# A change to a kernel

A Trainium2 kernel in Tile. Each change is traced through the code before it is run; then its result is given, and at the end why.

## The inputs

From the reference program:

~~~python
D_MODEL = 1024
BATCH = 1
SEQ = 512
DEPTH = 1
HEAD_DIM = 64
N_HEADS_MOBA = 8
N_HEADS_SB = 8
WIDTH_MOBA = N_HEADS_MOBA * HEAD_DIM
WIDTH_SB = N_HEADS_SB * HEAD_DIM
MOBA_BLOCK = 256
MOBA_TOPK = 3
MOBA_Q_CHUNK = 16
SB_Q_BLOCK = 128
REL_BUCKETS = 32
REL_MAX_DIST = 128
NORM_EPS = 1e-6
NEG_INF = -1e30
PROJ_SPLITS = [WIDTH_MOBA] * 4 + [WIDTH_SB] * 4 + [D_MODEL] * 2
IN_WIDTH = sum(PROJ_SPLITS)
SPLIT_POINTS = [int(c) for c in np.cumsum(PROJ_SPLITS)[:-1]]
kernel_name = "hybrid_moba_stickbreaking_block"
_drawn_inputs = setup_inputs
def setup_inputs(seed: int = 0) -> dict:
    key = jax.random.key(seed)
    ks = jax.random.split(key, 10)
    f32 = jnp.float32
    x = jax.random.normal(ks[0], (BATCH, SEQ, D_MODEL), f32)
    norm_w = 1.0 + 0.02 * jax.random.normal(ks[1], (DEPTH, D_MODEL), f32)
    w_in = jax.random.normal(ks[2], (DEPTH, D_MODEL, IN_WIDTH), f32) * D_MODEL ** -0.5
    merge_gate_b = 0.01 * jax.random.normal(ks[3], (DEPTH, 2 * D_MODEL), f32)
    q_norm_w = 1.0 + 0.02 * jax.random.normal(ks[4], (DEPTH, HEAD_DIM), f32)
    k_norm_w = 1.0 + 0.02 * jax.random.normal(ks[5], (DEPTH, HEAD_DIM), f32)
    rel_bias = 0.2 * jax.random.normal(ks[6], (N_HEADS_MOBA, REL_BUCKETS), f32)
    w_up_moba = jax.random.normal(ks[7], (DEPTH, WIDTH_MOBA, D_MODEL), f32) * WIDTH_MOBA ** -0.5
    w_up_sb = jax.random.normal(ks[8], (DEPTH, WIDTH_SB, D_MODEL), f32) * WIDTH_SB ** -0.5
    w_out = jax.random.normal(ks[9], (DEPTH, D_MODEL, D_MODEL), f32) * D_MODEL ** -0.5
    return {"x": x, "norm_w": norm_w, "w_in": w_in, "merge_gate_b": merge_gate_b,
            "q_norm_w": q_norm_w, "k_norm_w": k_norm_w, "rel_bias": rel_bias,
            "w_up_moba": w_up_moba, "w_up_sb": w_up_sb, "w_out": w_out}
def setup_inputs(seed=0):
    import zlib
    import numpy as np
    out = dict(_drawn_inputs(seed))
    spreads = {}
    factors = {'norm_w': 7.659,
     'merge_gate_b': 42.633,
     'q_norm_w': 8.0,
     'k_norm_w': 8.0,
     'rel_bias': 6.823}
    for name, (base, spread) in spreads.items():
        noise = np.random.default_rng([zlib.crc32(name.encode()), seed]).standard_normal(out[name].shape)
        drawn = base * np.exp(spread * noise) if base else spread * noise
        out[name] = __import__('jax').numpy.asarray(drawn.astype(out[name].dtype))
    for name, factor in factors.items():
        out[name] = (out[name] * factor).astype(out[name].dtype)
    return out
~~~

## The kernel

This version passes the check below.

~~~python
from contextlib import ExitStack, nullcontext
import numpy as np
import concourse.bass as bass
import concourse.tile as tile
from concourse import mybir
from concourse._compat import with_exitstack
F32 = mybir.dt.float32
F32R = mybir.dt.float32r
BF16 = mybir.dt.bfloat16
AF = mybir.ActivationFunctionType
ALU = mybir.AluOpType
AX = mybir.AxisListType
P = 128
S = 512
HS = S // 2
D = 1024
KT = D // P
NT = S // P
H = 8
HD = 64
BUCKETS = 32
MAX_DIST = 128
EPS = 1e-6
BIG = 1e30
TW = S + P
SM = 32
WARM = 9
BLK = [0, 4, 7, 9, 10]
PQ = BLK[-1] * 32
TERMS = {"T1": ("11", "12"), "T2": ("22", "T1"), "T3": ("22", "12"), "T4": ("21", "T2")}
BLOCKS = [b + h for b in ("11", "21", "12", "22") for h in "ab"]
OUT = [b + h for b in ("11", "21", "T2", "T1", "T3", "22", "T4") for h in "ab"]
SUMS = {(4, 1): ("T1a",), (5, 1): ("T1b",), (6, 1): ("T2a",)}
Y_SUMS = {0: ("T2b",), 2: ("T3a", "T3b"), 5: ("T4a", "T4b")}
FRONT = ("g:0", "g:1", "g:2", "g:3", "g:4", "g:5", "g:6")
FILLS = ("q:0", "k:0", "za:0", "",
         "q:1", "k:1", "za:1", "",
         "q:2", "k:2", "za:2", "",
         "q:3", "k:3", "za:3", "",
         "zb:0", "g:7", "zb:1", "g:8",
         "g:9", "zb:2", "up:0", "g:10",
         "g:11", "zb:3", "up:1", "g:12",
         "g:13", "up:2", "up:3", "g:14",
         "", "", "g:15")
@with_exitstack
def hybrid_layer(ctx: ExitStack, tc: tile.TileContext, x, xT, w, rel, out):
    nc = tc.nc
    V, A, G, T = nc.vector, nc.scalar, nc.gpsimd, nc.tensor
    PSUM = bass.MemoryType.PSUM
    cp = ctx.enter_context(tc.tile_pool(name="cp", bufs=1))
    wp = ctx.enter_context(tc.tile_pool(name="wp", bufs=3))
    xp = ctx.enter_context(tc.tile_pool(name="xp", bufs=8))
    vp = ctx.enter_context(tc.tile_pool(name="vp", bufs=8))
    gp = ctx.enter_context(tc.tile_pool(name="gp", bufs=30))
    tp = ctx.enter_context(tc.tile_pool(name="tp", bufs=4))
    dp = ctx.enter_context(tc.tile_pool(name="dp", bufs=1, space=bass.MemoryType.DRAM))
    pp = ctx.enter_context(tc.tile_pool(name="pp", bufs=2, space=PSUM))
    BANKS = {"pj": 2, "s": 6}
    def bank(tag, name):
        return pp.tile([P, S], F32, tag=tag, bufs=BANKS[tag], name=name)
    def slot(name, dt=F32):
        return gp.tile([P, S], dt, tag="g", name=name)
    x0 = cp.tile([P, SM + S], F32, name="x0")
    raw0 = wp.tile([P, 1024], F32, tag="wr", bufs=3, name="wr0")
    nc.sync.dma_start(x0[:, :SM + P], xT[:, :SM + P])
    nc.scalar.dma_start(raw0[:, :S], w[0][:, :S])
    warm = tp.tile([P, P], BF16, tag="sx", bufs=2, name="warm")
    V.memset(warm, 0.0)
    half = cp.tile([P, NT], F32, name="half")
    G.memset(half, -0.5)
    spare = cp.tile([P, NT], F32, name="spare")
    A.activation(spare, half, AF.Copy)
    e_dr = dp.tile([H, TW], F32, name="e_dr")
    rb = cp.tile([H, BUCKETS], F32, name="rb")
    nc.gpsimd.dma_start(rb, rel)
    sm = x0[:, :SM]
    nw, mb, qw, kw = sm[:, 0:8], sm[:, 8:24], sm[:, 24:25], sm[:, 25:26]
    ahead, low, sums = [], {}, {}
    turn_of = cp.tile([1, 1], F32, name="turn_of")
    WO = w.shape[0] - len(BLOCKS)
    WV, VOUT = 8, [("v", b + h) for b in ("11", "21", "22", "T2", "T1", "T3", "T4") for h in "ab"]
    stream = list(range(WV)) + list(range(16, 16 + len(FRONT))) + VOUT + list(range(16 + len(FRONT), WO)) + OUT
    def block(name, base):
        return w[base + BLOCKS.index(name)]
    def load_v(name, part, after):
        t = vp.tile([P, H // 2, 2, P], F32, tag="v", name=f"v{name}{part}").rearrange("p a b d -> p (a b d)")
        sums["v", name + part] = t
        with tc.issue_after(after):
            return nc.gpsimd.dma_start(t, block(TERMS[name][0] + part, WV)).ins
    def add_v(name, part, after):
        if name == "T4":
            sums["v", "T4" + part] = sums["v", "T2" + part]
        two = TERMS[name][1] if name != "T4" else "21"
        src = sums["v", two + part] if two[0] == "T" else block(two + part, WV)
        with tc.issue_after(after):
            return nc.gpsimd.dma_start(sums["v", name + part], src, accum_op=ALU.add).ins
    def each(step, names, after):
        for name in names:
            for half in "ab":
                after = step(name, half, after)
        return after
    def sum_w(names, done):
        with tc.issue_after(G.tensor_copy(turn_of, done[:1, :1].bitcast(F32)).ins):
            for n in range(2):
                for name in names:
                    if n == 0:
                        sums[name] = vp.tile([P, H // 2, 2, P], F32, tag="v", name=name).rearrange("p a b d -> p (a b d)")
                    blk = TERMS[name[:2]][n]
                    src = sums[blk + name[2]] if blk[0] == "T" else w[WO + BLOCKS.index(blk + name[2])]
                    nc.gpsimd.dma_start(sums[name], src, **({"accum_op": ALU.add} if n else {}))
    count = [0]
    def load_w():
        while len(ahead) < 3 and count[0] < len(stream):
            ahead.append(fetch_w(count[0]))
            count[0] += 1
        return ahead.pop(0)
    def fetch_w(c):
        cuts = ((0, 512), (512, 1024)) if c < 2 else ((0, 1024),)
        item = stream[c]
        if item in sums:
            raw = sums[item]
        else:
            src = w[item] if isinstance(item, int) else block(item[1], WV) if item[0] == "v" else block(item, WO)
            raw = wp.tile([P, 1024], F32, tag="wr", bufs=3, name=f"wr{c}") if c else raw0
            for a, b in cuts:
                if a == 0 and 0 < c < 4:
                    raw_x(2 * c)
                if a or c:
                    nc.sync.dma_start(raw[:, a:b], src[:, a:b])
                if a == 0 and c < 4:
                    for k in (0, 1) if c == 0 else (2 * c + 1,):
                        raw_x(k)
        hi = wp.tile([P, 1024], F32R, tag="wh", name=f"wh{c}")
        lo = wp.tile([P, 1024], F32R, tag="wl", name=f"wl{c}")
        if c == 0:
            low[c] = load_x(0)
        for a, b in cuts:
            A.activation(hi[:, a:b], raw[:, a:b], AF.Copy)
            with tc.issue_after(low[0]) if c == 0 else nullcontext():
                low[c] = V.tensor_tensor(lo[:, a:b], raw[:, a:b], hi[:, a:b].bitcast(F32), op=ALU.subtract).ins
        return hi, lo
    xH, xL = [], []
    xraw = {}
    def raw_x(k):
        if k == 0:
            xraw[k] = x0[:, SM:]
            nc.sync.dma_start(x0[:, SM + P:], xT[:, SM + P:SM + S])
        else:
            xraw[k] = slot(f"xr{k}")
            nc.sync.dma_start(xraw[k], xT[:, SM + k * S:SM + (k + 1) * S])
    def load_x(k):
        raw = xraw[k]
        h = xp.tile([P, S], F32R, tag="xh", name=f"xh{k}")
        l = xp.tile([P, S], F32R, tag="xl", name=f"xl{k}")
        if k == 0:
            for cs in (slice(0, P), slice(P, S)):
                V.tensor_scalar(h[:, cs], raw[:, cs], nw[:, k:k + 1], None, op0=ALU.mult)
        else:
            A.activation(h, raw, AF.Copy, scale=nw[:, k:k + 1])
        last = V.scalar_tensor_tensor(l, raw, nw[:, k:k + 1], h.bitcast(F32), op0=ALU.mult, op1=ALU.subtract)
        xH.append(h)
        xL.append(l)
        return last.ins
    pw = bank("pj", "pwarm")
    for i in range(WARM):
        T.matmul(pw.rearrange("p (i t) -> p i t", t=P), warm, warm.unsqueeze(1).to_broadcast([P, NT, P]),
                 start=True, stop=True)
    GROUPS = (("s", "s", "s", "s"), ("s", "s", "pj", "pj"))
    def mm3(ps, aH, aL, bH, bL, start, stop, on=False):
        T.matmul(ps, aH, bL, start=start, stop=False, skip_group_check=on)
        T.matmul(ps, aL, bH, start=False, stop=False, skip_group_check=on)
        T.matmul(ps, aH, bH, start=False, stop=stop, skip_group_check=on)
    def section_tc(group, name, first=False, hooks=None):
        ps = [bank(GROUPS[group][t], f"{name}{t}") for t in range(NT)]
        for c in range(4):
            hi, lo = load_w()
            if first:
                for k in (2 * c, 2 * c + 1)[c == 0:]:
                    load_x(k)
            if first and c == 0:
                opening(ps, hi, lo)
            for kk, t in steps(c) if not first or c else ():
                k = 2 * c + kk
                cs = slice(kk * S, (kk + 1) * S)
                ts = slice(t * P, (t + 1) * P)
                mm3(ps[t], xH[k][:, ts], xL[k][:, ts], hi[:, cs], lo[:, cs], k == 0, k == KT - 1)
            if hooks and c in hooks:
                hooks[c]()
        return ps
    def section_k(hooks):
        psr = bank("pj", "psR")
        ps = [bank(GROUPS[1][t], f"ka{t}") for t in range(NT)]
        w_of = [load_w()]
        for c in range(4):
            tiles = ((0, range(3)), (1, range(3)), (0, (3,)), (1, (3,))) if c == 0 else ((c, range(NT)),) if c > 1 else ()
            for n, (cc, ts_of) in enumerate(tiles):
                if cc == len(w_of):
                    w_of.append(load_w())
                hi, lo = w_of[cc]
                for kk, t in ([(kk, t) for t in ts_of for kk in range(2)] if cc == 3 else
                              [(kk, t) for kk in range(2) for t in ts_of]):
                    k = 2 * cc + kk
                    cs, ts = slice(kk * S, (kk + 1) * S), slice(t * P, (t + 1) * P)
                    mm3(ps[t], xH[k][:, ts], xL[k][:, ts], hi[:, cs], lo[:, cs], k == 0, k == KT - 1)
                if c == 0 and n == 0:
                    spread_rows(psr)
            hooks[c]()
        return ps
    def opening(ps, hi, lo):
        for k in range(2):
            for n, (x, y) in enumerate(((xH, hi), (xL, hi), (xH, lo))):
                for t in range(NT):
                    T.matmul(ps[t], x[k][:, t * P:(t + 1) * P], y[:, k * S:(k + 1) * S],
                             start=(k == 0 and n == 0), stop=False)
    def steps(c, n=NT):
        if c == 3:
            return [(kk, i) for i in range(n) for kk in range(2)]
        return [(kk, i) for kk in range(2) for i in range(n)]
    ss = cp.tile([P, 2, NT], F32, name="ss")
    r = cp.tile([P, NT], F32, name="r")
    ones = cp.tile([P, P], F32, name="ones")
    G.memset(ones, 1.0)
    def row_norm():
        for t in range(NT):
            for m in range(2):
                xn = slot(f"xn{t}{m}")
                nc.sync.dma_start(xn, x[t * P:(t + 1) * P, m * S:(m + 1) * S])
                A.activation(xn, xn, AF.Square, accum_out=ss[:, m, t:t + 1])
        with tc.issue_after(ready):
            G.tensor_tensor(r, ss[:, 0, :], ss[:, 1, :], op=ALU.add)
        G.tensor_scalar(r, r, 1.0 / D, EPS, op0=ALU.mult, op1=ALU.add)
        G.tensor_tensor(r, r, half, op=ALU.pow)
    begin = cp.tile([P, S], F32, name="begin")
    G.memset(begin, 0.0)
    G.affine_select(out=begin, in_=begin, pattern=[[-1, S]], compare_op=ALU.not_equal, fill=1.0, base=S - P - 1,
                    channel_multiplier=1)
    oms = [cp.tile([P, n + 1], F32, name=f"om{n}{i}") for i, n in enumerate((P, 2 * P, S, S))]
    for om in oms:
        G.memset(om[:, om.shape[1] - 1:], 1.0)
    e_sb = cp.tile([H, TW], F32, name="e_sb")
    G.memset(e_sb, BIG)
    for b, m, n in _t5_runs():
        ready = G.tensor_scalar(e_sb[:, m:m + n], rb[:, b:b + 1].to_broadcast([H, n]), -1.0, 1.0, op0=ALU.mult,
                                op1=ALU.mult).ins
    nc.gpsimd.dma_start(e_dr, e_sb)
    ps_qa = section_tc(0, "qa", first=True, hooks={3: row_norm})
    r2 = {name: cp.tile([P, NT], F32, name=f"r2{name}") for name in ("qa", "ka")}
    G.tensor_tensor(r2["qa"], r, r, op=ALU.mult)
    loaded = each(load_v, ("T1", "T2"), G.tensor_scalar(r2["ka"], r2["qa"], 1.0 / HD, None, op0=ALU.mult).ins)
    R = cp.tile([P, S], F32, name="R")
    diag = slot("diag")
    V.tensor_tensor(diag.rearrange("p (t q) -> p t q", t=NT),
                    begin[:, S - P - 1:S - 1].unsqueeze(1).to_broadcast([P, NT, P]),
                    r.unsqueeze(2).to_broadcast([P, NT, P]), op=ALU.mult)
    def spread_rows(ps):
        T.matmul(ps, ones, diag, start=True, stop=True)
        A.activation(R, ps, AF.Copy)
    def normalize(k):
        raw = xraw[k]
        V.scalar_tensor_tensor(raw, raw, nw[:, k:k + 1], R, op0=ALU.mult, op1=ALU.mult)
        A.activation(xH[k], raw, AF.Copy)
        V.tensor_tensor(xL[k], raw, xH[k].bitcast(F32), op=ALU.subtract)
    mixed = {}
    def mix_x(k):
        a, b = xraw[k], xraw[k + 4]
        left, right = slice(0, HS), slice(HS, S)
        V.tensor_tensor(b[:, right], a[:, right], b[:, right], op=ALU.subtract)
        V.tensor_tensor(a[:, right], a[:, left], a[:, right], op=ALU.subtract)
        V.tensor_tensor(a[:, left], b[:, right], a[:, left], op=ALU.subtract)
        V.tensor_tensor(b[:, left], b[:, left], a[:, left], op=ALU.add)
        h = tp.tile([P, 4 * PQ], F32R, tag="pt", bufs=4, name=f"mx{k}")
        if k < 2:
            l = tp.tile([P, 4 * PQ], F32R, tag="turned", bufs=2, name=f"ml{k}")
            l = [l[:, n * S:(n + 1) * S] for n in range(2)]
        else:
            l = [tp.tile([P, S], F32R, tag=("p3", "sx")[n], bufs=2, name=f"ml{k}{n}") for n in range(2)]
        for n, raw in enumerate((a, b)):
            hi, lo = h[:, n * S:(n + 1) * S], l[n]
            A.activation(hi, raw, AF.Copy)
            V.tensor_tensor(lo, raw, hi.bitcast(F32), op=ALU.subtract)
            for cs, name in ((left, ("S2", "S4")[n]), (right, ("S3", "S1")[n])):
                mixed[name, k] = hi[:, cs], lo[:, cs]
    def load_bias(h):
        bt = oms[2 + h % 2][:, :S]
        nc.sync.dma_start(bt, bass.AP(tensor=e_dr.tensor, offset=e_dr.offset + h * TW, ap=[[1, P], [1, S]]))
        return bt
    def blocks(a):
        return a.rearrange("p (i t) -> p i t", t=P)
    def mirror(a):
        return blocks(a)[:, :, ::-1]
    def head_norm(ps, name, scale, after=None, behind=None):
        st = tp.tile([P, NT, H], F32, tag="st", bufs=2, name=f"{name}st")
        for t in range(NT):
            sq = tp.tile([P, S], F32, tag="sx", bufs=2, name=f"{name}sq{t}")
            A.activation(sq, ps[t], AF.Square)
            V.reduce_sum(st[:, t, :], sq.rearrange("p (h d) -> p h d", h=H), axis=AX.X)
            with tc.issue_after(after) if after else nullcontext():
                G.tensor_scalar(st[:, t, :], st[:, t, :], r2[name][:, t:t + 1], scale * EPS, op0=ALU.mult, op1=ALU.add)
            G.tensor_tensor(st[:, t, :], st[:, t, :], half[:, :1].to_broadcast([P, H]), op=ALU.pow)
            last[name] = after = G.tensor_scalar(st[:, t, :], st[:, t, :], r[:, t:t + 1], None, op0=ALU.mult).ins
            if behind and t in behind:
                after = behind[t](after)
        return st
    def head_rows(ps, name, st):
        rows = []
        for t in range(NT):
            n = slot(f"{name}n{t}")
            V.tensor_tensor(n.rearrange("p (h d) -> p h d", h=H), ps[t].rearrange("p (h d) -> p h d", h=H),
                            st[:, t, :].unsqueeze(2).to_broadcast([P, H, HD]), op=ALU.mult)
            rows.append(n)
        return rows
    def split(ps, name, scale):
        hi, lo = slot(f"{name}h", F32R), slot(f"{name}l", F32R)
        A.activation(hi, ps, AF.Copy, scale=scale)
        V.scalar_tensor_tensor(lo, ps, scale, hi.bitcast(F32), op0=ALU.mult, op1=ALU.subtract)
        return hi, lo
    def flip(rows, name):
        dr = dp.tile([S, S], F32, name=f"{name}dr")
        for half in range(2):
            tr = vp.tile([P, H // 2, 2, P], F32, tag="v", name=f"{name}t{half}")
            tr = tr.rearrange("p a b d -> p (a b d)").rearrange("p (k i r) -> p k i r", k=8, i=NT)
            for i in range(NT):
                V.transpose(tr[:, :, i, :], rows[i][:, half * 256:(half + 1) * 256].rearrange("p (k c) -> p k c", k=8))
            for a in range(4):
                nc.sync.dma_start(bass.AP(tensor=dr.tensor, offset=dr.offset + half * 256 * S + a * P,
                                          ap=[[S, 32], [32 * S, 8], [1, P]]),
                                  tr[a * 32:(a + 1) * 32].rearrange("c k i r -> c k (i r)"))
        return dr
    def fetch(dr, name):
        res = []
        for p in range(H // 2):
            res.append(slot(f"{name}T{p}"))
            with tc.issue_after(summed[-1]):
                nc.gpsimd.dma_start(res[p], dr[p * P:(p + 1) * P, :])
        return res
    def by_block(a):
        return a.rearrange("p i (a r) -> p i a r", a=4)
    def split_flipped(raws, name):
        res = []
        for p, raw in enumerate(raws):
            hi, lo = slot(f"{name}{p}h", F32R), slot(f"{name}{p}l", F32R)
            src = raw.rearrange("p (a i r) -> p i a r", a=4, i=NT)
            h, l = (by_block(blocks(x)) for x in (hi, lo))
            if name == "qa":
                whole = slot(f"{name}{p}")
                A.activation(by_block(mirror(whole)), src, AF.Copy, scale=nqk)
                src, h, l = whole, hi, lo
            A.activation(h, src, AF.Copy)
            V.tensor_tensor(l, src, h.bitcast(F32), op=ALU.subtract)
            res.append((hi, lo))
        return res
    nqk = cp.tile([P, 1], F32, name="nqk")
    G.tensor_scalar(nqk, qw, -1.0, kw, op0=ALU.mult, op1=ALU.mult)
    st, last, qa, ka, summed = {}, {}, [], [], []
    def norm(ps, name, scale, **order):
        st[name] = head_norm(ps, name, scale, **order)
    def spread(ps, name):
        with tc.issue_after(low[count[0] - 2]):
            rows = head_rows(ps, name, st[name])
        flipped[name] = flip(rows, name)
    flipped, raws = {}, {}
    def bring(name):
        raws[name] = fetch(flipped[name], name)
    ps_ka = section_k({0: lambda: norm(ps_qa, "qa", float(HD), after=loaded, behind={
                                           1: lambda after: each(add_v, ("T1",), after),
                                           3: lambda after: summed.append(each(load_v, ("T3",), each(add_v, ("T2",), after)))}),
                                       1: lambda: (normalize(0), normalize(1)),
                                       2: lambda: (normalize(2), normalize(3)),
                                       3: lambda: (normalize(4), normalize(5), normalize(6), normalize(7),
                                                   spread(ps_qa, "qa"))})
    home = ["s"]
    def chunk_ct(name):
        hi, lo = load_w()
        ps = bank(home[0], name)
        for k in range(KT):
            ks = slice(k * P, (k + 1) * P)
            mm3(ps, hi[:, ks], lo[:, ks], xH[k], xL[k], k == 0, k == KT - 1)
        return ps
    def scores(br, p, q, k, res):
        (qh, ql), (kh, kl) = q[p], k[p]
        for grp in ((3,), (2,), (1, 0)):
            ps = [bank("s", f"s{br}{2 * p + b}{grp[0]}") for b in range(2)]
            c = 0
            for i in grp:
                n = (i + 1) * P
                for m, (x, y) in enumerate(((qh, kl), (ql, kh), (qh, kh))):
                    for b in range(2):
                        o = slice(b * HD, (b + 1) * HD)
                        T.matmul(ps[b][:, c:c + n], x[o, i * P:(i + 1) * P], y[o, :n], start=m == 0, stop=m == 2)
                for b in range(2):
                    res[2 * p + b][i] = ps[b][:, c:c + n]
                c += n
    def softmax(h, sc, rows, bias, tiles):
        for i in tiles:
            n = (i + 1) * P
            p = tp.tile([P, n], F32, tag=f"p{i}", bufs=2, name=f"pa{h}{i}")
            m = tp.tile([P, 3], F32, tag="m", bufs=8, name=f"m{h}{i}")
            V.tensor_tensor_reduce(p, sc[i], bias[:, S - n:], scale=1.0, scalar=3e38, op0=ALU.add,
                                   op1=ALU.min, accum_out=m[:, 0:1])
            A.activation(p, p, AF.Exp, bias=m[:, 0:1], scale=-1.0, accum_out=m[:, 1:2])
            V.reciprocal(m[:, 2:3], m[:, 1:2])
            V.tensor_scalar(p, p, m[:, 2:3], None, op0=ALU.mult)
            rows[i] = p
    def stick(h, sc, rows, bias, tiles):
        for i in tiles:
            n = (i + 1) * P
            z = sc[i]
            om = oms[i]
            e = om.shape[1]
            A.activation(om[:, e - 1 - n:e - 1], z, AF.Sigmoid, scale=-1.0)
            p = tp.tile([P, n], F32, tag=f"p{i}", bufs=2, name=f"pb{h}{i}")
            A.activation(p, z, AF.Sigmoid)
            sx = tp.tile([P, S], F32, tag="sx", bufs=2, name=f"sx{h}{i}")
            V.tensor_tensor_scan(sx[:, n - 1::-1] if n == S else sx[:, :n][:, ::-1], om[:, e - n:][:, ::-1],
                                 begin[:, S - n:][:, ::-1], 0.0, op0=ALU.mult, op1=ALU.add)
            V.tensor_tensor(p, p, sx[:, :n], op=ALU.mult)
            rows[i] = p
    def turn(br, h, rows):
        turned = tp.tile([P, 4, BLK[-1], 32], F32, tag="turned", bufs=2, name=f"turned{br}{h}")
        for i in (3, 2, 1, 0):
            for j in range(0, i + 1, 2):
                n = min(2, i + 1 - j)
                step = (BLK[j + 1] - 1 - BLK[j]) if n == 2 else 1
                at = BLK[j] + i - j
                V.transpose(turned[:, :, at:at + (n - 1) * step + 1:step, :].rearrange("p q j r -> p j q r"),
                            rows[i][:, j * P:(j + n) * P].rearrange("p (j q c) -> p j q c", j=n, q=4))
        return turned
    def put(br, h, turned):
        dr = dp.tile([P, 4 * PQ], F32, tag="pd", bufs=4, name=f"pd{br}{h}")
        for a in range(4):
            nc.sync.dma_start(bass.AP(tensor=dr.tensor, offset=dr.offset + a * PQ,
                                      ap=[[4 * PQ, 32], [32 * 4 * PQ, 4], [1, PQ]]),
                              turned[a * 32:(a + 1) * 32].rearrange("c q k r -> c q (k r)"))
        return dr
    def get(br, h, dr):
        pt = tp.tile([P, 4 * PQ], F32, tag="pt", bufs=4, name=f"pt{br}{h}")
        nc.scalar.dma_start(pt, dr)
        return pt
    ocol = {}
    def weighted(tag, br, p, vv, pts):
        po = bank(tag, f"po{br}{p}")
        for j in reversed(range(NT)):
            for b in range(2):
                o, c = slice(b * HD, (b + 1) * HD), (2 * p + b) * HD
                src = pts[b].rearrange("p (a n) -> p a n", a=4)[:, :, BLK[j] * 32:BLK[j + 1] * 32]
                T.matmul(po[o, :].rearrange("p (a n) -> p a n", a=4)[:, :, j * 32:], vv[j][:, c:c + HD], src,
                         start=j == NT - 1, stop=j == 0, skip_group_check=True)
        ocol[br, p] = u = slot(f"o{br}{p}")
        dst, z = (by_block((mirror if br == "a" else blocks)(x)) for x in (u, zr[br, p]))
        V.tensor_tensor(dst, po.rearrange("p (a i r) -> p a i r", a=4, i=4).rearrange("p a i r -> p i a r"), z,
                        op=ALU.mult)
    zr, qb, kb = {}, [], []
    def f_z(br, p):
        ps = chunk_ct(f"z{br}{p}")
        zr[br, p] = slot(f"z{br}{p}")
        A.activation(zr[br, p], ps, AF.Sigmoid)
        V.tensor_tensor(zr[br, p], ps, zr[br, p], op=ALU.mult)
    def f_q(p):
        qb.append(split(chunk_ct(f"qb{p}"), f"qb{p}", HD ** -0.5))
    def f_k(p):
        kb.append(split(chunk_ct(f"kb{p}"), f"kb{p}", 1.0))
    gates = {}
    def f_g(i):
        ps = chunk_ct(f"gl{i}")
        g = slot(f"gl{i}")
        A.activation(g, ps, AF.Sigmoid, bias=mb[:, i:i + 1])
        gates[i] = g
    for i, word in enumerate(FRONT):
        f_g(int(word.split(":")[1]))
        if i == 0:
            norm(ps_ka, "ka", 1.0, after=summed[0])
            mix_x(0)
        elif i == 1:
            mix_x(1)
            summed.append(each(add_v, ("T3",), last["ka"]))
        elif i == 2:
            bring("qa")
            mix_x(2)
        elif i == 3:
            spread(ps_ka, "ka")
            mix_x(3)
        elif i == 4:
            bring("ka")
        elif i == 5:
            qa.extend(split_flipped(raws["qa"], "qa"))
    def product(ps, a, start):
        for c in range(2):
            hi, lo = load_w()
            for kk, t in ([(kk, t) for kk in range(2) for t in range(2)] if c == 0 else
                          [(kk, t) for t in range(2) for kk in range(2)]):
                k = 2 * c + kk
                ts, cs = slice(t * P, (t + 1) * P), slice(kk * S, (kk + 1) * S)
                mm3(ps[t], a[k][0][:, ts], a[k][1][:, ts], hi[:, cs], lo[:, cs], start and k == 0, k == 3, True)
    def values():
        v_of = {}
        for br in "ab":
            two = [vp.tile([P, H // 2, 2, P], F32, tag="v", name=f"v{br}s{t}").rearrange("p a b d -> p (a b d)")
                   for t in range(2)]
            v_of[br] = [two[t // 2][:, t % 2 * S:(t % 2 + 1) * S] for t in range(NT)]
        a11, a12 = ([(xH[k + d][:, :HS], xL[k + d][:, :HS]) for k in range(4)] for d in (0, 4))
        a22 = [(xH[k + 4][:, HS:], xL[k + 4][:, HS:]) for k in range(4)]
        s1, s2, s3, s4 = ([mixed[f"S{n}", k] for k in range(4)] for n in (1, 2, 3, 4))
        X, Z, Y = ([bank("s", f"v{n}{t}") for t in range(2)] for n in "xzy")
        product(X, a11, True)
        for t in range(2):
            A.activation(v_of["a"][t], X[t], AF.Copy)
        product(Z, a12, True)
        for t in range(2):
            V.tensor_tensor(v_of["a"][t], Z[t], v_of["a"][t], op=ALU.add)
        product(Y, s4, True)
        top = [slot(f"vb{t}") for t in range(2)]
        for t in range(2):
            A.activation(top[t], Y[t], AF.Copy)
        product(X, s2, False)
        for t in range(2):
            V.tensor_tensor(top[t], top[t], X[t], op=ALU.subtract)
        ka.extend(split_flipped(raws["ka"], "ka"))
        each(add_v, ("T4",), last["ka"])
        Y = [bank("s", f"vw{t}") for t in range(2)]
        product(Y, s1, True)
        for t in range(2):
            A.activation(v_of["b"][2 + t], Y[t], AF.Copy)
        for t in range(2):
            V.tensor_tensor(v_of["b"][t], Y[t], top[t], op=ALU.add)
        product(X, s3, False)
        for t in range(2):
            V.tensor_tensor(v_of["b"][2 + t], v_of["b"][2 + t], X[t], op=ALU.subtract)
        product(X, a22, False)
        for t in range(2):
            A.activation(v_of["a"][2 + t], X[t], AF.Copy)
        return v_of
    v_of = values()
    oH, oL = {}, {}
    def split_o(br, p):
        u = ocol[br, p]
        oH[br, p] = slot(f"oh{br}{p}", F32R)
        oL[br, p] = slot(f"ol{br}{p}", F32R)
        A.activation(oH[br, p], u, AF.Copy)
        V.tensor_tensor(oL[br, p], u, oH[br, p].bitcast(F32), op=ALU.subtract)
    yH, yL = [], []
    sH, sL, s3 = [], [], []
    def up(br, c):
        hi, lo = load_w()
        for u in range(2):
            n = 2 * c + u
            ps = bank(home[0] if br == "a" or n > 5 else "s", f"y{br}{n}")
            for p in range(4):
                ks = slice((u * 4 + p) * P, (u * 4 + p + 1) * P)
                mm3(ps, hi[:, ks], lo[:, ks], oH[br, p], oL[br, p], p == 0, p == 3)
            g = gates[n if br == "a" else 8 + n]
            V.tensor_tensor(g, ps, g, op=ALU.mult)
            if br == "b":
                V.tensor_tensor(g, g, gates[n], op=ALU.add)
                split_y(n)
                if n in Y_SUMS:
                    sum_w(Y_SUMS[n], yH[n])
    def split_y(n):
        g = gates[8 + n]
        yH.append(xp.tile([P, S], F32R, tag="xh", name=f"yh{n}"))
        yL.append(xp.tile([P, S], F32R, tag="xl", name=f"yl{n}"))
        part(yH[n], yL[n], g, slice(0, HS))
    def part(hi, lo, raw, cs, at=None):
        at = at or cs
        A.activation(hi[:, at], raw[:, cs], AF.Copy)
        V.tensor_tensor(lo[:, at], raw[:, cs], hi[:, at].bitcast(F32), op=ALU.subtract)
    def sums_21(k):
        d, a, b = gates[k], gates[8 + k], gates[12 + k]
        V.tensor_tensor(d[:, :HS], a[:, :HS], a[:, HS:], op=ALU.subtract)
        V.tensor_tensor(a[:, HS:], a[:, HS:], b[:, HS:], op=ALU.subtract)
        V.tensor_tensor(a[:, :HS], a[:, HS:], a[:, :HS], op=ALU.subtract)
        sH.append(slot(f"sh{k}", F32R))
        sL.append(slot(f"sl{k}", F32R))
        part(sH[k], sL[k], a, slice(0, S))
    def sum_4(k):
        a, b = gates[8 + k], gates[12 + k]
        V.tensor_tensor(b[:, :HS], b[:, :HS], a[:, :HS], op=ALU.add)
        part(yH[k], yL[k], b, slice(0, HS), slice(HS, S))
    def split_3(k):
        t = slot(f"s3{k}", F32R)
        s3.append((t[:, :HS], t[:, HS:]))
        part(*s3[k], gates[k], slice(0, HS))
    make = {"za": lambda i: f_z("a", i), "zb": lambda i: f_z("b", i), "q": f_q, "k": f_k, "g": f_g,
            "up": lambda i: up("a", i)}
    fills = [[(kind, int(i)) for kind, i in (word.split(":") for word in part.split())] for part in FILLS]
    def fill(tag="pj"):
        home[0] = tag
        for kind, i in fills.pop(0):
            make[kind](i)
    PAIRS = [("a", p) for p in range(H // 2)] + [("b", p) for p in range(H // 2)]
    done = {}
    def head(m, b):
        return PAIRS[m][0], 2 * PAIRS[m][1] + b
    def finish(m, tag="s"):
        br, p = PAIRS[m]
        weighted(tag, br, p, v_of[br], [done.pop((m, b)) for b in range(2)])
        split_o(br, p)
    for m, (br, p) in enumerate(PAIRS):
        q, k = (qa, ka) if br == "a" else (qb, kb)
        sc, rw = {h: [None] * NT for h in (2 * p, 2 * p + 1)}, {h: [None] * NT for h in (2 * p, 2 * p + 1)}
        scores(br, p, q, k, sc)
        for b in range(2):
            h = 2 * p + b
            bias = load_bias(h) if br == "a" else None
            (softmax if br == "a" else stick)(h, sc[h], rw[h], bias, (3, 2, 1, 0))
            done[m, b] = put(br, h, turn(br, h, rw[h]))
            fill()
            if not b:
                done[m, 0] = get(*head(m, 0), done[m, 0])
                if m > 1:
                    finish(m - 1)
        for b in range(2):
            if m == 1 and not b:
                finish(0)
            if not b:
                done[m, 1] = get(*head(m, 1), done[m, 1])
            if (m, b) in SUMS:
                sum_w(SUMS[m, b], done[m, b])
            fill("pj" if b or not fills[1] and m < len(PAIRS) - 1 else "s")
    fill()
    fill("s")
    finish(len(PAIRS) - 1)
    fill()
    assert not fills
    for c in range(4):
        up("b", c)
    left, right = slice(0, HS), slice(HS, S)
    A11 = [(yH[k][:, left], yL[k][:, left]) for k in range(4)]
    A12 = [(yH[k + 4][:, left], yL[k + 4][:, left]) for k in range(4)]
    A22 = [(yH[k + 4][:, right], yL[k + 4][:, right]) for k in range(4)]
    S4 = [(yH[k][:, right], yL[k][:, right]) for k in range(4)]
    def rows_of(r, c, t):
        return slice((2 * r + t) * P, (2 * r + t + 1) * P), slice(c * S, (c + 1) * S)
    def residual(r, c):
        res = []
        for t in range(2):
            res.append(slot(f"xres{r}{c}{t}"))
            nc.sync.dma_start(res[t], x[rows_of(r, c, t)])
        return res
    def store(res, r, c, late=True):
        for t in range(2):
            ts, ms = rows_of(r, c, t)
            if late:
                nc.gpsimd.dma_start(res[t], x[ts, ms], accum_op=ALU.add)
            nc.sync.dma_start(out[ts, ms], res[t])
    def take(ps, name):
        res = [slot(f"{name}{t}") for t in range(2)]
        for t in range(2):
            A.activation(res[t], ps[t], AF.Copy)
        return res
    def add(res, a, b, op=ALU.add):
        for t in range(2):
            V.tensor_tensor(res[t], a[t], b[t], op=op)
    X, Z = ([bank("s", f"{n}{t}") for t in range(2)] for n in ("ox", "oz"))
    product(X, A11, True)
    for k in range(4):
        sums_21(k)
        if k == 1:
            r11 = take(X, "r11")
    S1 = [(sH[k][:, right], sL[k][:, right]) for k in range(4)]
    S2 = [(sH[k][:, left], sL[k][:, left]) for k in range(4)]
    product(Z, A12, True)
    add(r11, Z, r11)
    store(r11, 0, 0)
    r12 = residual(0, 1)
    product(X, S2, False)
    for k in range(4):
        split_3(k)
    add(r12, r12, X, ALU.subtract)
    Y = [bank("s", f"oy{t}") for t in range(2)]
    product(Y, S1, True)
    r22 = take(Y, "r22")
    for k in range(4):
        sum_4(k)
    product(X, s3, False)
    for k in range(4, KT):
        part(yH[k], yL[k], gates[8 + k], right)
    add(r22, r22, X, ALU.subtract)
    store(r22, 1, 1)
    r21 = residual(1, 0)
    V.tensor_tensor(r21[1][:, right], X[1][:, right], r21[1][:, right], op=ALU.add)
    product(Y, S4, False)
    add(r12, Y, r12)
    store(r12, 0, 1, False)
    last = bank("pj", "last")
    parts = ((0, X[0], 0, S), (1, X[1], 0, HS), (1, last, HS, S))
    for c in range(2):
        hi, lo = load_w()
        for t, ps, a, b in parts:
            for kk in range(2):
                k = 2 * c + kk
                ts, cs = slice(t * P, (t + 1) * P), slice(kk * S + a, kk * S + b)
                mm3(ps[:, :b - a], A22[k][0][:, ts], A22[k][1][:, ts], hi[:, cs], lo[:, cs], ps is last and k == 0,
                    k == 3, True)
            if c:
                V.tensor_tensor(r21[t][:, a:b], ps[:, :b - a], r21[t][:, a:b], op=ALU.add)
                nc.sync.dma_start(out[(2 + t) * P:(3 + t) * P, a:b], r21[t][:, a:b])
def _t5_runs():
    dist = S - 1 - np.arange(S)
    exact = BUCKETS // 2
    nf = np.maximum(dist, 1).astype(np.float32)
    large = exact + (np.log(nf / np.float32(exact)) / np.float32(np.log(MAX_DIST / exact))
                     * (BUCKETS - exact)).astype(np.int32)
    bucket = np.where(dist < exact, dist, np.minimum(large, BUCKETS - 1))
    edges = [0] + [int(m) for m in np.flatnonzero(np.diff(bucket)) + 1] + [S]
    return [(int(bucket[a]), a, b - a) for a, b in zip(edges, edges[1:])]
def _layout(x, norm_w, w_in, merge_gate_b, q_norm_w, k_norm_w, rel_bias, w_up_moba, w_up_sb, w_out):
    x2 = np.ascontiguousarray(x[0])
    xT = x2.T.reshape(KT, P, S).transpose(1, 0, 2).reshape(P, KT * S)
    win = w_in[0]
    parts = []
    def rows(a):
        parts.append(a.reshape(-1, 2, P, S).transpose(0, 2, 1, 3).reshape(-1, P, 1024))
    def cols(a):
        parts.append(a.reshape(KT, P, -1, P).transpose(2, 1, 0, 3).reshape(-1, P, 1024))
    def cut(c, n=S):
        return win[:, c:c + n]
    def ups(a):
        return a.reshape(4, P, 4, 2, P).transpose(2, 1, 3, 0, 4).reshape(4, P, 1024)
    for c in (0, 512, 1024, 3072):
        rows(cut(c))
    ua, ub = ups(w_up_moba[0]), ups(w_up_sb[0])
    first = {"za": 1536, "g": 4096, "q": 2048, "k": 2560, "zb": 3584}
    for kind, i in (word.split(":") for word in " ".join(FRONT + FILLS).split()):
        if kind == "up":
            parts.append(ua[int(i):int(i) + 1])
        else:
            cols(cut(first[kind] + int(i) * P, P))
    parts.append(ub)
    for m in range(2):
        rows(w_out[0][:, m * S:(m + 1) * S])
    w = np.ascontiguousarray(np.concatenate(parts, axis=0))
    small = np.zeros((P, SM), np.float32)
    small[:, 0:8] = norm_w[0].reshape(KT, P).T
    small[:, 8:24] = merge_gate_b[0].reshape(16, P).T
    small[:, 24] = np.tile(q_norm_w[0], 2)
    small[:, 25] = np.tile(k_norm_w[0], 2)
    xT = np.ascontiguousarray(np.concatenate([small, xT], axis=1))
    return {"x": x2, "xT": xT, "w": w, "rel": np.ascontiguousarray(rel_bias)}
def kernel(**inputs):
    import concourse.bacc as bacc
    from concourse.bass_utils import run_bass_kernel_spmd
    arrays = _layout(**{k: np.asarray(v) for k, v in inputs.items()})
    nc = bacc.Bacc("TRN2", target_bir_lowering=False, num_devices=1,
                   dynamic_dma_scratch_size=1024)
    feeds, args = {}, []
    for name, a in arrays.items():
        feeds[f"in_{name}"] = a
        args.append(nc.dram_tensor(f"in_{name}", a.shape, mybir.dt.from_np(a.dtype), kind="ExternalInput").ap())
    args.append(nc.dram_tensor("out_y", (S, D), F32, kind="ExternalOutput").ap())
    with tile.TileContext(nc) as tc:
        hybrid_layer(tc, *args)
    r = run_bass_kernel_spmd(nc, [feeds], core_ids=[0])
    return r.results[0]["out_y"].reshape(1, S, D)
~~~

## The check

Each version is built for the chip and then run in the instruction-level simulator with its race detector on. The run must end, and the outputs must be finite and agree with the reference within bounds. A version can fail by a data race, a semaphore race, a deadlock, NaN or inf, wrong values, a read of memory that it has not written, or a refusal by the build. The simulator fills memory that was never written with NaN and refuses most reads of bytes that still belong to an earlier tile. Tile gives a tile its slot at its first write; tiles of one tag take their slots in the order in which the code first writes them, while other ready work may be reordered; a deadlock over slots is found when the kernel is built. The race detector takes semaphore waits and drains, with what follows from them, as order. Queue order serves between TensorE's matmuls and transposes, except in the row-tile case below; on another engine it does not order a compute instruction's write after an earlier compute instruction's read, whatever the distance. It also counts as data races, when nothing orders them, two engines on one PSUM bank and 32-partition quadrant, reads included; two matmuls from different row tiles of one tiling mode into one bank and quadrant; and two Pool instructions in which different Q7 cores both read or both write the same 16 partitions, the cores being counted from each operand's start partition. A wait on an engine's compute instruction covers its earlier compute instructions. Most reads of SBUF or PSUM bytes last written under another tensor's name are refused, padding included.

## Change 1, to the kernel above

~~~diff
--- before.py
+++ after.py
@@ -72,7 +72,6 @@
     A.activation(spare, half, AF.Copy)
     e_dr = dp.tile([H, TW], F32, name="e_dr")
     rb = cp.tile([H, BUCKETS], F32, name="rb")
-    nc.gpsimd.dma_start(rb, rel)
     sm = x0[:, :SM]
     nw, mb, qw, kw = sm[:, 0:8], sm[:, 8:24], sm[:, 24:25], sm[:, 25:26]
     ahead, low, sums = [], {}, {}
@@ -148,6 +147,8 @@
         else:
             xraw[k] = slot(f"xr{k}")
             nc.sync.dma_start(xraw[k], xT[:, SM + k * S:SM + (k + 1) * S])
+        if k == 4:
+            nc.sync.dma_start(rb, rel)
     def load_x(k):
         raw = xraw[k]
         h = xp.tile([P, S], F32R, tag="xh", name=f"xh{k}")
@@ -220,6 +221,8 @@
     r = cp.tile([P, NT], F32, name="r")
     ones = cp.tile([P, P], F32, name="ones")
     G.memset(ones, 1.0)
+    ones_r = cp.tile([P, P], F32R, name="ones_r")
+    A.activation(ones_r, ones, AF.Copy)
     def row_norm():
         for t in range(NT):
             for m in range(2):
@@ -252,8 +255,12 @@
     V.tensor_tensor(diag.rearrange("p (t q) -> p t q", t=NT),
                     begin[:, S - P - 1:S - 1].unsqueeze(1).to_broadcast([P, NT, P]),
                     r.unsqueeze(2).to_broadcast([P, NT, P]), op=ALU.mult)
+    diag_of = [slot(f"diag{n}", F32R) for n in range(2)]
+    A.activation(diag_of[0], diag, AF.Copy)
+    V.tensor_tensor(diag_of[1], diag, diag_of[0].bitcast(F32), op=ALU.subtract)
     def spread_rows(ps):
-        T.matmul(ps, ones, diag, start=True, stop=True)
+        T.matmul(ps, ones_r, diag_of[1], start=True, stop=False)
+        T.matmul(ps, ones_r, diag_of[0], start=False, stop=True)
         A.activation(R, ps, AF.Copy)
     def normalize(k):
         raw = xraw[k]
@@ -378,18 +385,19 @@
         return ps
     def scores(br, p, q, k, res):
         (qh, ql), (kh, kl) = q[p], k[p]
-        for grp in ((3,), (2,), (1, 0)):
-            ps = [bank("s", f"s{br}{2 * p + b}{grp[0]}") for b in range(2)]
-            c = 0
-            for i in grp:
-                n = (i + 1) * P
-                for m, (x, y) in enumerate(((qh, kl), (ql, kh), (qh, kh))):
+        at = {3: ("x", 0), 2: ("y", 0), 1: ("z", 0), 0: ("z", 2 * P)}
+        ps = {}
+        for grp in ((3, 0), (2,), (1,)):
+            for m, (x, y) in enumerate(((qh, kl), (ql, kh), (qh, kh))):
+                for i in grp:
+                    n = (i + 1) * P
                     for b in range(2):
+                        key, c = at[i]
+                        if (key, b) not in ps:
+                            ps[key, b] = bank("s", f"s{br}{2 * p + b}{key}")
                         o = slice(b * HD, (b + 1) * HD)
-                        T.matmul(ps[b][:, c:c + n], x[o, i * P:(i + 1) * P], y[o, :n], start=m == 0, stop=m == 2)
-                for b in range(2):
-                    res[2 * p + b][i] = ps[b][:, c:c + n]
-                c += n
+                        res[2 * p + b][i] = ps[key, b][:, c:c + n]
+                        T.matmul(res[2 * p + b][i], x[o, i * P:(i + 1) * P], y[o, :n], start=m == 0, stop=m == 2)
     def softmax(h, sc, rows, bias, tiles):
         for i in tiles:
             n = (i + 1) * P
@@ -598,6 +606,8 @@
         q, k = (qa, ka) if br == "a" else (qb, kb)
         sc, rw = {h: [None] * NT for h in (2 * p, 2 * p + 1)}, {h: [None] * NT for h in (2 * p, 2 * p + 1)}
         scores(br, p, q, k, sc)
+        if m > 4:
+            finish(m - 1, "pj")
         for b in range(2):
             h = 2 * p + b
             bias = load_bias(h) if br == "a" else None
@@ -606,7 +616,7 @@
             fill()
             if not b:
                 done[m, 0] = get(*head(m, 0), done[m, 0])
-                if m > 1:
+                if 1 < m < 5:
                     finish(m - 1)
         for b in range(2):
             if m == 1 and not b:
~~~

### Trace

1. The hunks, in the diff's order.
- Hunk 1 removes `nc.gpsimd.dma_start(rb, rel)`, which filled `rb`, [8, 32] F32 in pool `cp`.
- Hunk 2 adds `nc.sync.dma_start(rb, rel)` inside `raw_x` under `if k == 4`.
- Hunk 3 adds `ones_r`, [128, 128] F32R in `cp`, written by ScalarE from `ones`.
- Hunk 4 adds two F32R slots of tag `g` (`diag0`, `diag1`) and makes `spread_rows` two accumulating matmuls into `psR` (tag `pj`).
- Hunk 5 reorders `scores`: groups (3, 0), (2,), (1,) with banks x, z, y for each head, tag `s`.
- Hunk 6 adds `finish(m - 1, "pj")` after `scores` for m of 5 to 7.
- Hunk 7 restricts the older `finish(m - 1)` to m of 2 to 4.

2. Hunks 1 and 2: who writes `rb` before its first read? The only reader is the loop `for b, m, n in _t5_runs(): ready = G.tensor_scalar(e_sb[:, m:m + n], rb[:, b:b + 1].to_broadcast([H, n]), ...)`. It stands at the kernel's top level, after `G.memset(e_sb, BIG)` and before `nc.gpsimd.dma_start(e_dr, e_sb)`. The line `ps_qa = section_tc(0, "qa", first=True, ...)` comes after both.

3. When is `raw_x(4)` called? `raw_x` is called only in `fetch_w`, `fetch_w` only in `load_w`, and `load_w` in `section_tc`, `section_k`, `chunk_ct`, `product`, `up` and the tail. The first of these to run is `section_tc` for qa. Its first `load_w` runs `fetch_w(0)`, giving `raw_x(0)` and `raw_x(1)`. `fetch_w(1)` gives `raw_x(2)` and `raw_x(3)`. `fetch_w(2)` starts with `raw_x(2 * c)`, which is `raw_x(4)`. All three run in the first `load_w`, since `while len(ahead) < 3` fetches three.

Could something above call `load_w` earlier? Between the definition of `load_w` and the bucket loop stand definitions, the warm matmuls on `warm`, memsets, the `ones_r` copy and `affine_select`. None calls it; the early loads of `x0` and `raw0` are direct DMAs. The DMA into `rb` is therefore traced after every read of `rb`.

4. Does dependency tracking rescue this? Tile derives its edges from the order in which accesses are traced. A read followed by a write gives a write-after-read edge: the DMA would wait for the Pool reads, not the reverse. No `add_manual_dep` turns it round. The tile also receives its slot at its first write, and here 32 columns are read when no write of `rb` has been traced. The read therefore finds bytes that nobody has written under that name. In the simulator they are unwritten NaN, or the access is refused at once. This holds on every schedule. Were the read allowed, the NaN would pass through `e_sb`, `e_dr` and `load_bias` into the MoBA softmax.

5. Hunk 3: space. In bytes per partition, padded to 32, `cp` was 15488, `wp` 36864, `xp` 32768, `vp` 32768, `gp` 61440 and `tp` 45568. That is 224896 in all. `ones_r` adds 512, giving 225408. The limit is 229376 less the 1024 of DMA scratch that the kernel asks for, about 228,200, so about 2,800 remain. `ones` is filled by `G.memset(ones, 1.0)` before the ScalarE copy. Space closes.

6. Hunk 4: `diag0` takes the rounded value and `diag1` the remainder, both written before `spread_rows` is called in `section_k`. The first matmul has `start=True` over all 512 columns and the second has `start=False`, so the second adds. The stationary value 1.0 survives rounding. ScalarE reads `psR` after the second matmul. The two extra slots are held while seven `xr` tiles and the `xn` tiles come and go, well within 30, and are free after those matmuls. This closes.

7. Hunk 5: does the `start` of row block 1 destroy row block 0 in bank z? Block 0 writes columns 256 to 383 with m of 0, 1, 2 during group (3, 0). The three matmuls finish their sum before group (1,) begins. The Trainium skill's PSUM page says that `first_mm` clears bits and not data, so the finished columns 256 to 383 stay while block 1 writes 0 to 255. Blocks 3 and 0, whose matmuls alternate, sit in different banks.

The two heads use row tiles at partitions 0 and 64. The bank key carries `b`, so they never share a bank. Each pair takes six `s` tiles, x, z, y for two heads, equal to the six slots. Their readers in `softmax` and `stick` depend on nothing in the next `scores`. This closes.

8. Hunks 6 and 7: is each pair finished once, with its inputs ready? `finish(0)` falls in m of 1, pairs 1 to 3 in m of 2 to 4, pairs 4 to 6 in m of 5 to 7 after `scores`, and pair 7 after the loop. At m = 5, `done[4, 0]` and `done[4, 1]` have both been replaced by `get`. The gate `zr["b", 0]` comes from fill 16 at m = 4, `zb:1` from fill 18, and `zb:2` from fill 21 at m = 5, before `finish(6)` at m = 7.

9. Could the `g` slots and `pj` banks block each other? After m = 3 there are 30 live `g` tiles: 7 gates, 16 of qb and kb, one z, 6 of oH and oL. Scores at m = 4 free 4, and the fills and `finish(3)` then bring the demand to 31 at `g:8`. Its sigmoid waits for scores at m = 5, holding one `pj` bank. Those scores need only `s` banks, so they run and free 4 slots. Then `po` for pair 4 takes the other `pj` bank, and `finish(4)` asks for three slots, 30 in all. The same pattern holds at m = 6 and m = 7. No cycle appears.

10. Weighing: the arithmetic, banks, slots and space of hunks 3 to 7 close. The moved load of `rb` does not. Its writer is traced after its only readers, on every schedule. The forecast is a failure by a read of memory that was never written; a NaN or a build refusal would be only another face of that same read.

Verdict before the run: it reads memory that it has not written, or goes out of bounds (chance of passing: 3 in 100).

### Result

The version read memory that it had not written, or went out of bounds.

~~~text
RuntimeError: Attempt to read data for sbuf tensor rb_89 (id: 11) accessed memory that's uninitialized
~~~

## Trying a fix

Steps 3 and 4 found this. The message's `rb_89` is the tile `rb` that the Pool loop over `_t5_runs()` reads before `raw_x(4)` is traced. A repair must trace a load before that loop; beside the tile's declaration suffices and keeps it on `nc.sync`.

~~~diff
--- before.py
+++ after.py
@@ -73,4 +73,5 @@
     e_dr = dp.tile([H, TW], F32, name="e_dr")
     rb = cp.tile([H, BUCKETS], F32, name="rb")
+    nc.sync.dma_start(rb, rel)
     sm = x0[:, :SM]
     nw, mb, qw, kw = sm[:, 0:8], sm[:, 8:24], sm[:, 24:25], sm[:, 25:26]
@@ -148,6 +149,4 @@
             xraw[k] = slot(f"xr{k}")
             nc.sync.dma_start(xraw[k], xT[:, SM + k * S:SM + (k + 1) * S])
-        if k == 4:
-            nc.sync.dma_start(rb, rel)
     def load_x(k):
         raw = xraw[k]
~~~

The load of `rb` is now traced before `G.tensor_scalar` reads it, so each Pool read waits for the DMA's completion. Nothing is allocated, and space stays at 225408 of about 228,200 bytes. The load still leaves the Pool queue. What remains is a fault hidden behind the first, in the simulator; the slots of tag `g` reach a demand of 31 against 30 at `g:8`, and `finish(m - 1, "pj")` takes a bank early, but a deadlock over slots is found when the kernel is built, and change 1 got past its build. Both appear to drain, so a pass is likely. Chance of passing: 83 in 100.

The patched version passed the check.

The run confirms that a load of `rb` written before the Pool loop is enough; the patched version was not run on a chip. The patch cures the fault. It gives up the place behind `raw_x(4)`: on `nc.sync` the load now stands ahead of the rest of `xT`. The "fault hidden behind the first" did not show, but no run tested hunks 3 to 7 alone.

## Why change 1 failed

Tile takes dependencies from the order in which the code writes accesses, so a later write can only wait for earlier reads. Before the change, `nc.gpsimd.dma_start(rb, rel)` stood above the loop and gave each read its writer. A chip would be harmed too (not run): the table would be built from whatever bytes the tile held.

The trace in hindsight. Steps 2 and 3 decided it, and they hold. One clause of step 6 is wrong without effect: the `xn` tiles are all read before `diag` can be written, since `diag` needs `r`, and `xr1` to `xr7` do not go during the life of the two extra slots, since `normalize` and `mix_x` read them afterwards; seven `xr` and three `diag` tiles are still well within 30. The space total recounts to 224896 bytes, 225408 with `ones_r`, against about 228,200; the slot counts of step 9 recount to 30, 31 and 30. Step 4 left open whether the read gives NaN or is refused; the message shows a refusal. The patched version keeps the changes of hunks 3 to 7, so their bank, slot and accumulation doubts are settled together for the simulator. The trace named no second fault, and the run showed none.

To carry over. When a load is moved into a helper that runs later, find the first call that reaches it and check that every reader of the loaded bytes is traced after that call. Tile orders conflicting accesses to the same bytes as the code writes them and cannot turn a late write into an earlier one.
